# A change to a kernel

A Trainium2 kernel in Tile. Each change is traced through the code before it is run; then its result is given, and at the end why.

## The inputs

From the reference program:

~~~python
D_MODEL = 1024
BATCH = 1
SEQ = 2048
DEPTH = 2
DENSE_HEAD_DIM = 128
N_FOX_HEADS = 4
N_SB_HEADS = 4
FOX_W = N_FOX_HEADS * DENSE_HEAD_DIM
SB_W = N_SB_HEADS * DENSE_HEAD_DIM
EVEN_WIDTH = FOX_W + SB_W
EVEN_SIZES = (FOX_W, FOX_W, FOX_W, N_FOX_HEADS, SB_W, SB_W, SB_W, EVEN_WIDTH)
EVEN_IN = sum(EVEN_SIZES)
DIL_HEAD_DIM = 64
DILATED_PAIRS = ((128, 1), (512, 4), (2048, 16))
N_DIL_GROUPS = len(DILATED_PAIRS)
N_DIL_HEADS = 8
DIL_W = N_DIL_GROUPS * N_DIL_HEADS * DIL_HEAD_DIM
ODD_WIDTH = N_DIL_HEADS * DIL_HEAD_DIM
ODD_SIZES = (DIL_W, DIL_W, DIL_W, ODD_WIDTH)
ODD_IN = sum(ODD_SIZES)
Q_BLOCK = 128
RMS_EPS = 1e-6
N_EVEN = (DEPTH + 1) // 2
N_ODD = DEPTH // 2
kernel_name = "hybrid_fox_stickbreak_dilated_gated"
_drawn_inputs = setup_inputs
def setup_inputs(seed: int = 0) -> dict:
    key = jax.random.key(seed)
    ks = jax.random.split(key, 13)
    f32 = jnp.float32
    x = jax.random.normal(ks[0], (BATCH, SEQ, D_MODEL), f32)
    even_norm = 1.0 + 0.02 * jax.random.normal(ks[1], (N_EVEN, D_MODEL), f32)
    even_w_in = jax.random.normal(ks[2], (N_EVEN, D_MODEL, EVEN_IN), f32) * D_MODEL ** -0.5
    even_b_f = (jnp.linspace(1.0, 4.0, N_FOX_HEADS, dtype=f32)[None, :]
                + 0.1 * jax.random.normal(ks[3], (N_EVEN, N_FOX_HEADS), f32))
    even_q_gain = 1.0 + 0.02 * jax.random.normal(ks[4], (N_EVEN, DENSE_HEAD_DIM), f32)
    even_k_gain = 1.0 + 0.02 * jax.random.normal(ks[5], (N_EVEN, DENSE_HEAD_DIM), f32)
    even_w_out = jax.random.normal(ks[6], (N_EVEN, EVEN_WIDTH, D_MODEL), f32) * EVEN_WIDTH ** -0.5
    odd_norm = 1.0 + 0.02 * jax.random.normal(ks[7], (N_ODD, D_MODEL), f32)
    odd_w_in = jax.random.normal(ks[8], (N_ODD, D_MODEL, ODD_IN), f32) * D_MODEL ** -0.5
    odd_q_gain = 1.0 + 0.02 * jax.random.normal(ks[9], (N_ODD, DIL_HEAD_DIM), f32)
    odd_k_gain = 1.0 + 0.02 * jax.random.normal(ks[10], (N_ODD, DIL_HEAD_DIM), f32)
    odd_w_out = jax.random.normal(ks[11], (N_ODD, ODD_WIDTH, D_MODEL), f32) * ODD_WIDTH ** -0.5
    return {"x": x, "even_norm": even_norm, "even_w_in": even_w_in, "even_b_f": even_b_f,
            "even_q_gain": even_q_gain, "even_k_gain": even_k_gain, "even_w_out": even_w_out,
            "odd_norm": odd_norm, "odd_w_in": odd_w_in, "odd_q_gain": odd_q_gain,
            "odd_k_gain": odd_k_gain, "odd_w_out": odd_w_out}
def setup_inputs(seed=0):
    import zlib
    import numpy as np
    out = dict(_drawn_inputs(seed))
    spreads = {}
    factors = {'even_norm': 5.184,
     'even_q_gain': 8.0,
     'even_k_gain': 8.0,
     'odd_norm': 8.0,
     'odd_q_gain': 8.0,
     'odd_k_gain': 8.0}
    for name, (base, spread) in spreads.items():
        noise = np.random.default_rng([zlib.crc32(name.encode()), seed]).standard_normal(out[name].shape)
        drawn = base * np.exp(spread * noise) if base else spread * noise
        out[name] = __import__('jax').numpy.asarray(drawn.astype(out[name].dtype))
    for name, factor in factors.items():
        out[name] = (out[name] * factor).astype(out[name].dtype)
    return out
~~~

## The kernel

This version passes the check below.

~~~python
import itertools
from contextlib import ExitStack
import concourse.bass as bass
import concourse.tile as tile
from concourse import mybir
from concourse._compat import with_exitstack
F32 = mybir.dt.float32
F32R = mybir.dt.float32r
BF = mybir.dt.bfloat16
AF = mybir.ActivationFunctionType
OP = mybir.AluOpType
AX = mybir.AxisListType
PSUM = bass.MemoryType.PSUM
DRAM = bass.MemoryType.DRAM
P = 128
S = 2048
D = 1024
KT = D // P
CH = 512
NCH = S // CH
TPC = CH // P
NTT = S // P
EPS = 1e-6
NEG = -1e30
GROUPS = ((128, 1), (512, 4), (2048, 16))
HEADS = 8
HD = 64
HG = 4
HW = HG * HD
UW = HW + 2 * HG
TABLE = "natural_log_exp_and_others"
class K:
    def __init__(self, ctx, tc):
        self.tc, self.nc = tc, tc.nc
        pool = lambda c, **a: c.enter_context(tc.tile_pool(reuse_waits="tile", **a))
        self.pool = pool
        self.consts = pool(ctx, name="consts", bufs=1)
        self.small = pool(ctx, name="small", bufs=3)
        self.bigs = pool(ctx, name="big", bufs=8)
        self.wps = pool(ctx, name="wp", bufs=4)
        self.raws = pool(ctx, name="raw", bufs=4)
        self.ws = pool(ctx, name="w", bufs=1)
        self.hs = pool(ctx, name="h", bufs=1)
        self.cs = pool(ctx, name="c", bufs=4)
        self.psum = ctx.enter_context(tc.tile_pool(name="psum", bufs=1, space=PSUM))
        self.dram = ctx.enter_context(tc.tile_pool(name="scratch", bufs=1, space=DRAM))
    def table(self):
        self.tc.keep_in_program_order(self.nc.scalar.preload_act_table_set(TABLE))
    def big(self, shape, dt=F32, name="big"):
        return self.bigs.tile(shape, dt, name=name, tag="big")
    def w4(self, shape, dt=F32, name="w4", tag="x"):
        return self.ws.tile(shape, dt, name=name, tag=tag, bufs=XB if tag == "x" else 1)
    def c2(self, shape=(P, CH), dt=F32, name="c2", tag="c"):
        return self.cs.tile(list(shape), dt, name=name, tag=tag, bufs={"c": 4, "res": 4}.get(tag, 2))
    def ps(self, tag, name="ps"):
        return self.psum.tile([P, CH], F32, name=name, tag=tag, bufs=4)
    def split(self, hi, lo, src, hi_on="act", lo_on="dve", scale=None):
        nc = self.nc
        if scale is not None:
            nc.scalar.activation(hi, src, AF.Copy, scale=scale)
            nc.vector.scalar_tensor_tensor(lo, src, scale, hi.bitcast(F32), op0=OP.mult, op1=OP.subtract)
            return
        if hi_on == "act":
            nc.scalar.activation(hi, src, AF.Copy)
        elif hi_on == "pool":
            nc.gpsimd.tensor_scalar(hi, src, 1.0, 1.0, op0=OP.mult, op1=OP.mult)
        else:
            nc.vector.tensor_copy(hi, src)
        (nc.vector if lo_on == "dve" else nc.gpsimd).tensor_tensor(lo, src, hi.bitcast(F32), op=OP.subtract)
    def mm3(self, out, a, b, start, stop):
        mm = self.nc.tensor.matmul
        mm(out, a[0], b[0], start=start, stop=False)
        mm(out, a[0], b[1], start=False, stop=False)
        mm(out, a[1], b[0], start=False, stop=stop)
    def rstd(self, ss, n, width):
        nc, sm = self.nc, self.small
        ms = sm.tile([P, n], F32, name="ms", tag=f"ms{n}")
        nc.vector.tensor_scalar(ms, ss, 1.0 / width, EPS, op0=OP.mult, op1=OP.add)
        lg = sm.tile([P, n], F32, name="lg", tag=f"lg{n}")
        nc.scalar.activation(lg, ms, AF.Ln)
        r = sm.tile([P, n], F32, name="r", tag=f"r{n}")
        nc.scalar.activation(r, lg, AF.Exp, scale=-0.5)
        t = sm.tile([P, n], F32, name="t", tag=f"t{n}")
        nc.vector.tensor_tensor(t, r, r, op=OP.mult)
        nc.vector.tensor_tensor(t, t, ms, op=OP.mult)
        nc.vector.tensor_scalar(t, t, -0.5, 1.5, op0=OP.mult, op1=OP.add)
        r2 = sm.tile([P, n], F32, name="r2", tag=f"r2{n}")
        nc.vector.tensor_tensor(r2, r, t, op=OP.mult)
        return r2
    def norms(self, cs, n, width):
        nc = self.nc
        ss = self.small.tile([P, len(cs) * n], F32, name="ss", tag=f"ss{n}")
        for g, c in enumerate(cs):
            sq = self.c2([P, n, width], name="sq")
            nc.scalar.activation(sq.rearrange("p a b -> p (a b)"), c, AF.Square)
            nc.vector.tensor_reduce(ss[:, g * n:(g + 1) * n], sq, axis=AX.X, op=OP.add)
        return self.rstd(ss, len(cs) * n, width).rearrange("p (g n) -> p g n", g=len(cs))
    def normalise(self, x):
        nc = self.nc
        ss = self.small.tile([P, 1], F32, name="ssx")
        nc.scalar.activation(self.c2([P, D], BF, name="junk"), x, AF.Square, accum_out=ss)
        nc.scalar.activation(x, x, AF.Copy, scale=self.rstd(ss, 1, D))
    def transposed(self, x, gain, dst, done=None):
        for z in range(2):
            pt = self.ps("t")
            for j in range(4):
                self.nc.tensor.transpose(pt[:, j * P:(j + 1) * P], x[:, (z * 4 + j) * P:(z * 4 + j + 1) * P], self.ident)
            d = dst(z)
            for j in range(4):
                c = z * 4 + j
                self.nc.scalar.activation(d[:, j], pt[:, j * P:(j + 1) * P], AF.Copy, scale=gain[:, c:c + 1])
            if done:
                done(z, d)
    def transpose_to(self, T, src, t, gain):
        nc = self.nc
        x = self.w4([P, D], name="xt")
        nc.sync.dma_start(x, src[t * P:(t + 1) * P, :])
        yield
        self.normalise(x)
        yield
        self.transposed(x, gain, lambda z: self.c2([P, 4, P], name="te"),
                        lambda z, d: nc.sync.dma_start(T[:, z * 4:(z + 1) * 4, t * P:(t + 1) * P], d))
A11, A12, S2, S3, S1, A22, S4 = range(7)
ROUND = S // 2
URGENT = 100
XB = 3
class Weights:
    def __init__(self, k, panels):
        self.k, self.ready = k, []
        self.loads = ((w, seg, i, q) for i, (w, seg) in enumerate(panels) for q in ("11", "21", "12", "22"))
        self.raw = {}
        self.loaded = 0
        self.gen = self.prepare(panels)
    def load(self, upto):
        nc = self.k.nc
        while self.loaded < upto:
            self.loaded += 1
            nxt = next(self.loads, None)
            if nxt is None:
                return
            w, seg, i, q = nxt
            n = sum(c[1] for c in seg[0])
            raw = self.k.raws.tile([P, 4, n], F32, name="wraw", tag="raw")
            rows = slice(0, CH) if q[0] == "1" else slice(CH, D)
            at = 0
            for c0, m in seg[int(q[1]) - 1]:
                nc.sync.dma_start(raw[:, :, at:at + m], w[rows, c0:c0 + m].rearrange("(k p) n -> p k n", p=P))
                at += m
            self.raw[i, q] = raw
    def prepare(self, panels):
        k, nc = self.k, self.k.nc
        for i, (w, seg) in enumerate(panels):
            n = sum(c[1] for c in seg[0])
            self.load(4 * i + 4)
            b11, b21, b12, b22 = [self.raw.pop((i, q)) for q in ("11", "21", "12", "22")]
            tt = lambda e, o, x, y, op, s: e.tensor_tensor(o[:, s], x[:, s], y[:, s], op=op)
            for j, (src, work) in enumerate((
                (b11, ()), (b21, ()),
                (b11, ((nc.gpsimd, b12, b22, b12, OP.subtract), (nc.gpsimd, b11, b12, b11, OP.add))),
                (b12, ()),
                (b11, ((nc.gpsimd, b21, b21, b11, OP.subtract), (nc.gpsimd, b11, b22, b11, OP.subtract))),
                (b21, ()), (b22, ()),
            )):
                for h in range(2):
                    s = slice(2 * h, 2 * h + 2)
                    for args in work:
                        tt(*args, s)
                    t = k.wps.tile([P, 2, 2, n], F32R, name="wop", tag="wp")
                    k.split(t[:, :, 0], t[:, :, 1], src[:, s], "act", "pool" if j in (1, 3, 5) else "dve")
                    self.ready.append(t)
                    yield
                if j >= 3:
                    self.load(4 * i + 2 + j)
    def ahead(self, n):
        while len(self.ready) < n and next(self.gen, "end") != "end":
            pass
    def get(self):
        self.ahead(3)
        return self.ready.pop(0)
def panel(k, A, W, mode, emit, tick, after=None, n=256):
    nc = k.nc
    ng = 4 if n > 256 else 2
    pairs = 4 // ng
    width = CH if n == 256 else n
    def product(j):
        banks = [k.ps("s" if ng == 2 or j % 2 else "t") for _ in range(ng)]
        a = A[j]
        for h in range(2):
            w = W.get()
            for g, bank in enumerate(banks):
                for p in range(1 if mode == "d" else pairs):
                    t = slice((g * pairs + p) * P, (g * pairs + p + 1) * P)
                    for i in range(2):
                        kk = 2 * h + i
                        x = [a[:, kk, z] if mode == "d" else a[:, kk, z, t] for z in range(2)]
                        y = [w[:, i, z, g * P:(g + 1) * P] if mode == "d" else w[:, i, z] for z in range(2)]
                        out = bank if mode == "d" else bank[:, p * n:(p + 1) * n]
                        k.mm3(out, *((y, x) if mode == "d" else (x, y)), p == kk == 0, kk == 3 and (mode == "d" or p == pairs - 1))
            tick()
        if after:
            after(j)
        return [bank[:, :width] for bank in banks]
    def plus(out, x, y):
        with k.tc.high_priority(URGENT):
            for g in range(ng):
                nc.vector.tensor_tensor(out[g], x[g], y[g], op=OP.add)
    def result(block, half, x, y):
        cs = []
        for g in range(ng):
            c = k.c2(name="c", tag="res")[:, :width]
            with k.tc.high_priority(URGENT):
                nc.vector.tensor_tensor(c, x[g], y[g], op=OP.add)
            cs.append(c)
        emit(block, half, cs)
    def kept(name):
        t = k.w4([P, ng, width], name=name, tag=name)
        return [t[:, g] for g in range(ng)]
    u, u3 = kept("u"), kept("u3")
    y = product(A11)
    with k.tc.high_priority(URGENT):
        for g in range(ng):
            nc.scalar.activation(u[g], y[g], AF.Copy)
    result(0, 0, u, product(A12))
    plus(u, u, product(S2))
    plus(u3, u, product(S3))
    y = product(S1)
    result(1, 1, u3, y)
    plus(u, u, y)
    result(1, 0, u3, product(A22))
    result(0, 1, u, product(S4))
def left(k, T, r, A, staged=True):
    nc = k.nc
    tt = lambda o, a, b, op, e=None: (e or nc.vector).tensor_tensor(o, a, b, op=op)
    sub, plus = OP.subtract, OP.add
    def new(name):
        t = k.big([P, 4, 2, CH], F32R, name=name)
        A.append(t)
        return t
    def put(t, kk, src):
        k.split(t[:, kk, 0], t[:, kk, 1], src, "act", "dve")
    tags = itertools.cycle(("ld", "q", "pT") if staged else ("c",))
    def piece(block, kk):
        c = k.c2(name="lp", tag=next(tags))
        t0 = r * ROUND + block * CH
        nc.sync.dma_start(c, T[:, kk, t0:t0 + CH])
        return c
    half = lambda t, kk: [t[:, kk, z].bitcast(F32) for z in range(2)]
    if staged:
        F = k.big([P, KT, CH], name="stage")
        for z in range(2):
            nc.sync.dma_start(F[:, z * 4:(z + 1) * 4], T[:, z * 4:(z + 1) * 4, r * ROUND:r * ROUND + CH])
    for z, name in enumerate(("A11", "A12")):
        t = new(name)
        for kk in range(4):
            put(t, kk, F[:, z * 4 + kk] if staged else piece(0, z * 4 + kk))
        yield
    t = new("S2")
    for kk in range(4):
        l21, s = piece(1, kk), piece(1, 4 + kk)
        tt(s, l21, s, plus, nc.gpsimd if kk % 2 else None)
        if staged:
            tt(s, s, F[:, kk], sub)
            tt(F[:, 4 + kk], F[:, 4 + kk], s, sub, nc.gpsimd)
            tt(F[:, kk], F[:, kk], l21, sub, nc.gpsimd if kk % 2 else None)
        else:
            for h in half(A[A11], kk):
                tt(s, s, h, sub)
        put(t, kk, s)
    yield
    t = new("S3")
    for kk in range(4):
        if staged:
            s = F[:, kk]
        else:
            s = piece(1, kk)
            hi, lo = half(A[A11], kk)
            tt(s, hi, s, sub)
            tt(s, s, lo, plus)
        put(t, kk, s)
    yield
    t = new("S1")
    for kk in range(4):
        l21, s = piece(1, kk), piece(1, 4 + kk)
        tt(s, l21, s, plus, nc.gpsimd if kk % 2 else None)
        put(t, kk, s)
    yield
    t = new("A22")
    for kk in range(4):
        put(t, kk, piece(1, 4 + kk))
    yield
    t = new("S4")
    for kk in range(4):
        if staged:
            s = F[:, 4 + kk]
        else:
            s = k.c2(name="lp")
            hi, lo = half(A[A12], kk)
            h2, l2 = half(A[S2], kk)
            tt(s, hi, h2, sub)
            tt(s, s, lo, plus)
            tt(s, s, l2, sub)
        put(t, kk, s)
    yield
def left_direct(k, x, A):
    nc = k.nc
    tt = lambda o, a, b, op: nc.vector.tensor_tensor(o, a, b, op=op)
    def load(t):
        xt = k.w4([P, D], name="xt", tag={2: "u", 3: "u3"}.get(t, "x"))
        for z in range(2):
            nc.sync.dma_start(xt[:, z * CH:(z + 1) * CH], x[t * P:(t + 1) * P, z * CH:(z + 1) * CH])
        xs[t] = xt
    def tile(t, F):
        if TPC <= t + 2 < 2 * TPC:
            load(t + 2)
        i = slice(t % TPC * P, (t % TPC + 1) * P)
        xt = xs.pop(t)
        k.normalise(xt)
        k.transposed(xt, k.ge, lambda z: F[:, z * 4:(z + 1) * 4, i])
        return i
    def put(j, i, src, hi_on="pool"):
        k.split(A[j][:, :, 0, i], A[j][:, :, 1, i], src, hi_on, "dve")
    xs = {}
    for t in range(TPC):
        load(t)
    yield
    fa = k.big([P, KT, CH], name="fa")
    A.extend([None] * 7)
    new = lambda *js: [A.__setitem__(j, k.big([P, 4, 2, CH], F32R, name=f"A{j}")) for j in js]
    new(A11, A12)
    for t in range(TPC):
        i = tile(t, fa)
        put(A11, i, fa[:, :4, i])
        put(A12, i, fa[:, 4:, i])
    fb = k.big([P, KT, CH], name="fb")
    new(S2)
    for t in range(TPC):
        i = tile(TPC + t, fb)
        s = k.c2([P, 4, P], name="s2")
        tt(s, fb[:, :4, i], fb[:, 4:, i], OP.add)
        tt(s, s, fa[:, :4, i], OP.subtract)
        put(S2, i, s)
        tt(fa[:, 4:, i], fa[:, 4:, i], s, OP.subtract)
    for j, src in ((S3, fa[:, :4]), (S1, fb[:, :4]), (A22, fb[:, 4:]), (S4, fa[:, 4:])):
        new(j)
        for kk in range(4):
            if j == S3:
                tt(fa[:, kk], fa[:, kk], fb[:, kk], OP.subtract)
            if j == S1:
                tt(fb[:, kk], fb[:, kk], fb[:, 4 + kk], OP.add)
            k.split(A[j][:, kk, 0], A[j][:, kk, 1], src[:, kk], "act", "dve")
def constants(k, cp, even_norm, odd_norm, even_b_f, even_q_gain, even_k_gain, odd_q_gain, odd_k_gain):
    nc, cs = k.nc, k.consts
    jp = cp.tile([P, P], F32, name="jp", tag="c")
    nc.gpsimd.iota(jp, pattern=[[1, P]], base=0, channel_multiplier=-1,
                   allow_small_or_imprecise_dtypes=True)
    k.ident = cs.tile([P, P], F32, name="ident")
    nc.vector.tensor_scalar(k.ident, jp, 0.0, None, op0=OP.is_equal)
    k.identb = cs.tile([P, P], BF, name="identb")
    nc.vector.tensor_scalar(k.identb, jp, 0.0, None, op0=OP.is_equal)
    k.after = cs.tile([P, P], BF, name="after")
    nc.vector.tensor_scalar(k.after, jp, 0.0, NEG, op0=OP.is_gt, op1=OP.mult)
    k.notbefore = cs.tile([P, P], BF, name="notbefore")
    nc.vector.tensor_scalar(k.notbefore, jp, 0.0, NEG, op0=OP.is_ge, op1=OP.mult)
    k.blocks = cs.tile([P, P], F32, name="blocks")
    nc.gpsimd.memset(k.blocks, 0.0)
    for h in range(4):
        b = slice(h * 32, (h + 1) * 32)
        nc.vector.tensor_scalar(k.blocks[b, b], jp[b, b], 0.0, None, op0=OP.is_gt)
    with nc.allow_non_contiguous_dma(reason="small vectors"):
        for name, src in (("ge", even_norm), ("go", odd_norm)):
            t = cs.tile([P, KT], F32, name=name)
            nc.sync.dma_start(t, src.rearrange("o (k p) -> p (o k)", p=P))
            setattr(k, name, t)
        for name, src in (("gq", even_q_gain), ("gk", even_k_gain)):
            t = cs.tile([P, 1], F32, name=name)
            nc.sync.dma_start(t, src.rearrange("o p -> p o"))
            setattr(k, name, t)
        k.bf = cs.tile([P, 4], F32, name="bf")
        nc.sync.dma_start(k.bf, even_b_f.to_broadcast([P, 4]))
        for name, src in (("oq", odd_q_gain), ("ok", odd_k_gain)):
            t = cs.tile([P, HD], F32, name=name)
            nc.sync.dma_start(t, src.to_broadcast([P, HD]))
            setattr(k, name, t)
    nc.vector.tensor_scalar(k.gq, k.gq, float(P) ** -0.5, None, op0=OP.mult)
    nc.vector.scalar_tensor_tensor(k.oq, k.oq, float(HD) ** -0.5, k.ok, op0=OP.mult, op1=OP.mult)
    k.dist = cs.tile([P, 2, P], F32, name="dist")
    far = cp.tile([P, P], F32, name="far", tag="c")
    for b in range(2):
        nc.vector.tensor_scalar(far, jp, 0.0, -NEG, op0=OP.is_lt if b == 0 else OP.is_gt, op1=OP.mult)
        nc.vector.tensor_scalar(k.dist[:, b], jp, -1.0, float(P) * (1 - b), op0=OP.mult, op1=OP.add)
        nc.vector.tensor_tensor(k.dist[:, b], k.dist[:, b], far, op=OP.max)
def each(emit):
    def run(block, half, cs):
        for g, c in enumerate(cs):
            emit(block, half, g, c)
    return run
class Pace:
    def __init__(self):
        self.jobs, self.count, self.every = [], 0, 1
    def add(self, *gens):
        self.jobs.extend(gens)
    def step(self):
        while self.jobs:
            if next(self.jobs[0], "end") != "end":
                return
            self.jobs.pop(0)
    def __call__(self):
        self.count += 1
        if self.count % self.every == 0:
            self.step()
    def finish(self):
        while self.jobs:
            self.step()
def staggered(gens):
    gens, flight = iter(gens), []
    while True:
        flight = [g for g in flight if next(g, "end") != "end"]
        g = next(gens, None)
        if g is not None:
            next(g)
            flight.append(g)
        elif not flight:
            return
        yield
def even_projection(k, x, w, first, first_left):
    tc, nc = k.tc, k.nc
    c2, dr = k.c2, k.dram
    k.fT = {n: dr.tile([P, 4, 2, S], F32R, name=f"f{n}T") for n in "qk"}
    k.sT = {n: dr.tile([P, 4, 2, S], F32R, name=f"s{n}T") for n in "qk"}
    k.v = {n: dr.tile([S, 2, CH], F32R, name=f"{n}v") for n in "fs"}
    k.gT = dr.tile([P, 8, S], F32, name="gT")
    k.ncum = dr.tile([4, S], F32, name="ncum")
    k.mixT = dr.tile([P, 8, S], F32, name="mixT")
    T = dr.tile([P, KT, S], F32, name="hT0")
    y = k.consts.tile([P, 4, 32], F32, name="y")
    nc.gpsimd.memset(y, 0.0)
    r = 0
    ring, turn = [None], [0]
    def spare():
        turn[0] += 1
        return ring[0][:, turn[0] % KT]
    at = lambda block, g, n: r * ROUND + block * CH + g * n
    def qk_fox(dst, gain):
        def emit(block, half, cs):
            rs = k.norms(cs, 4, P)
            for g, src in enumerate(cs):
                one(block, half, g, src, rs[:, g])
        def one(block, half, g, src, rs):
            qn = src.rearrange("p (a b) -> p a b", a=4)
            nc.vector.tensor_tensor(qn, qn, rs.unsqueeze(2).to_broadcast([P, 4, P]), op=OP.mult)
            pt = k.ps("t")
            for pr in range(2):
                for h in range(2):
                    c = (h * 2 + pr) * P
                    nc.tensor.transpose(pt[:, c:c + P], qn[:, pr * 2 + h], k.ident)
            hl = [spare(), spare()]
            k.split(hl[0], hl[1], pt, scale=gain)
            t0 = at(block, g, 256)
            for z in range(2):
                nc.sync.dma_start(dst[:, half * 2:half * 2 + 2, z, t0:t0 + 256].bitcast(F32),
                                  hl[z].rearrange("p (h t) -> p h t", h=2).bitcast(F32))
        return emit
    def value(dst, logits=False):
        def emit(block, half, g, src):
            m = 1 if logits else 2
            t0 = at(block, g, m * P)
            hl = [spare()[:, :m * 256].rearrange("p (r c) -> p r c", r=m) for _ in range(2)]
            s = src[:, :m * 256].rearrange("p (r c) -> p r c", r=m)
            k.split(hl[0], hl[1], s)
            for z in range(2):
                nc.sync.dma_start(
                    dst[t0:t0 + m * P, z, half * 256:(half + 1) * 256].rearrange("(r p) c -> p r c", p=P).bitcast(F32),
                    hl[z].bitcast(F32))
            if logits:
                h = slice(half * 2, half * 2 + 2)
                nc.vector.tensor_tensor(y[:, h, t0 // P], src[:, 256:258], k.bf[:, h], op=OP.add)
        return each(emit)
    def qk_sb(dst):
        def emit(block, half, g, src):
            hl = [spare(), spare()]
            k.split(hl[0], hl[1], src)
            t0 = at(block, 0, 0)
            for z in range(2):
                nc.sync.dma_start(dst[:, half * 2 + g, z, t0:t0 + CH].bitcast(F32), hl[z].bitcast(F32))
        return each(emit)
    def gate(g0):
        def emit(block, half, g, src):
            e = c2(name="g")
            nc.scalar.activation(e, src, AF.Silu)
            t0 = at(block, 0, 0)
            nc.sync.dma_start(k.gT[:, g0 + half * 2 + g, t0:t0 + CH], e)
        return each(emit)
    def forget():
        a = c2([P, 4, 32], name="ya")
        v = slice(0, NTT)
        nc.gpsimd.memset(a, 0.0)
        nc.scalar.activation(a[:, :, v], y[:, :, v], AF.Abs)
        nc.scalar.activation(a[:, :, v], a[:, :, v], AF.Exp, scale=-1.0)
        nc.scalar.activation(a[:, :, v], a[:, :, v], AF.Ln, bias=1.0)
        nc.vector.tensor_scalar(y[:, :, v], y[:, :, v], -1.0, 0.0, op0=OP.mult, op1=OP.max)
        nc.vector.tensor_tensor(a[:, :, v], a[:, :, v], y[:, :, v], op=OP.add)
        pt = k.ps("t")
        nc.tensor.transpose(pt[:, :P], a.rearrange("p h t -> p (h t)"), k.ident)
        cum = c2([P, P], name="cum")
        nc.vector.tensor_copy(cum, pt[:, :P])
        nc.vector.tensor_tensor_scan(cum, cum, cum, 0.0, OP.add, OP.bypass)
        po = k.ps("t")
        nc.tensor.matmul(po[:, :1], k.blocks, cum[:, P - 1:P], start=True, stop=True)
        off = k.small.tile([P, 1], F32, name="off")
        nc.vector.tensor_copy(off, po[:, :1])
        nc.vector.tensor_scalar(cum, cum, off, None, op0=OP.add)
        for h in range(4):
            nc.sync.dma_start(k.ncum[h].rearrange("(t p) -> t p", p=P), cum[h * 32:h * 32 + NTT])
    plain = lambda c0: [[(c0, 256)], [(c0 + 256, 256)]]
    kinds = [
        ("sq", plain(1540), "d", qk_sb(k.sT["q"])),
        ("sk", plain(2052), "d", qk_sb(k.sT["k"])),
        ("sv", plain(2564), "t", value(k.v["s"])),
        ("fv", [[(1024, 256), (1536, 2)], [(1280, 256), (1538, 2)]], "t", value(k.v["f"], True)),
        ("fk", plain(512), "t", qk_fox(k.fT["k"], k.gk)),
        ("fq", plain(0), "t", qk_fox(k.fT["q"], k.gq)),
        ("g0", plain(3076), "d", gate(0)),
        ("g1", plain(3588), "d", gate(4)),
    ]
    W = Weights(k, [(w, seg) for _ in range(2) for _, seg, _, _ in kinds])
    W.ahead(1)
    for _ in first:
        pass
    A = first_left
    tick = Pace()
    tick.every = 2
    for r in range(2):
        B = []
        nxt = left(k, T, 1, B)
        ring[0] = k.big([P, KT, CH], F32R, name="ring")
        for name, seg, mode, emit in kinds:
            if r == 0 and name == "sk":
                tick.add(staggered(k.transpose_to(T, x, t, k.ge) for t in range(TPC * 2, NTT)))
            last = r == 0 and name == "g1"
            panel(k, A, W, mode, emit, tick, (lambda j: next(nxt)) if last else None,
                  258 if name == "fv" else 256)
            if r == 1 and name == "fv":
                forget()
        A = B
def merged(*gens):
    live = [[g, n, 0] for g, n in gens]
    while live:
        live.sort(key=lambda e: (e[2] + 0.5) / e[1])
        e = live[0]
        if next(e[0], "end") == "end":
            live.remove(e)
        e[2] += 1
def even_attention(k, tail):
    tc, nc = k.tc, k.nc
    c2 = k.c2
    scale = float(P) ** -0.5
    heads, bias = {}, {}
    def load_head(kind, h):
        T, V = (k.fT, k.v["f"]) if kind == "f" else (k.sT, k.v["s"])
        kt = k.big([P, 4, 2, CH], F32R, name="kt")
        vt = k.big([P, 4, 2, TPC, P], F32R, name="vt")
        def chunk(c):
            s = slice(c * CH, (c + 1) * CH)
            nc.sync.dma_start(kt[:, c].bitcast(F32), T["k"][:, h, :, s].bitcast(F32))
            for z in range(2):
                nc.sync.dma_start(vt[:, c, z].bitcast(F32),
                                  V[s, z, h * P:(h + 1) * P].rearrange("(j p) d -> p j d", p=P).bitcast(F32))
        heads[kind, h] = kt, vt
        return chunk
    def load_q(kind, h, u):
        T = k.fT if kind == "f" else k.sT
        if kind == "f" and u % 2 == 0:
            c = u // 2
            bias[h, c] = c2(name="bias")
            nc.sync.dma_start(bias[h, c], k.ncum[h:h + 1, c * CH:(c + 1) * CH].to_broadcast([P, CH]))
        q = c2([P, 2, 2 * P], F32R, name="qT", tag="q")
        nc.sync.dma_start(q.bitcast(F32), T["q"][:, h, :, u * 2 * P:(u + 1) * 2 * P].bitcast(F32))
        return q
    def qk(kind, h, u, q, tile):
        kt, vt = heads[kind, h]
        c = u // 2
        for i in range(2):
            rows = tile[:, i]
            a = [q[:, z, i * P:(i + 1) * P] for z in range(2)]
            nk = (u * 2 + i + 1) * P
            carry = None
            for kc in range(c, -1, -1):
                n = CH if kc < c else nk - c * CH
                ps = k.ps("s")
                k.mm3(ps[:, :n], a, [kt[:, kc, z, :n] for z in range(2)], True, kc < c)
                if kc == c:
                    nc.tensor.matmul(ps[:, n - P:n], k.identb, k.after if kind == "f" else k.notbefore,
                                     start=False, stop=True)
                dst = rows[:, kc * CH:kc * CH + n]
                if kind == "f":
                    m = k.small.tile([P, 1], F32, name="m")
                    nc.vector.tensor_tensor_reduce(
                        out=dst, in0=ps[:, :n], in1=bias[h, kc][:, :n], op0=OP.add, op1=OP.max,
                        scale=1.0, scalar=3.0 * NEG if carry is None else carry, accum_out=m)
                    carry = m
                else:
                    o = c2(name="omb", tag="res")
                    nc.scalar.activation(o[:, :n], ps[:, :n], AF.Sigmoid, scale=-scale)
                    nc.scalar.activation(dst, ps[:, :n], AF.Sigmoid, scale=scale)
                    oo = o[:, :n]
                    nc.vector.tensor_tensor_scan(oo[:, ::-1], oo[:, ::-1], oo[:, ::-1],
                                                 1.0 if carry is None else carry, OP.mult, OP.bypass)
                    nc.gpsimd.tensor_tensor(dst[:, :n - 1], dst[:, :n - 1], o[:, 1:n], op=OP.mult)
                    if carry is not None:
                        nc.vector.tensor_tensor(dst[:, n - 1:n], dst[:, n - 1:n], carry, op=OP.mult)
                    carry = o[:, 0:1]
                yield
            if kind == "f":
                nm = k.small.tile([P, 1], F32, name="nm")
                nc.vector.tensor_scalar(nm, carry, -1.0, None, op0=OP.mult)
                den = k.small.tile([P, 2], F32, name="den")
                cuts = [(b, min(b + 2 * CH, nk)) for b in range(0, nk, 2 * CH)]
                for z, (b, e) in enumerate(cuts):
                    nc.scalar.activation(rows[:, b:e], rows[:, b:e], AF.Exp, bias=nm,
                                         accum_out=den[:, z:z + 1])
                if len(cuts) == 2:
                    nc.vector.tensor_tensor(den[:, :1], den[:, :1], den[:, 1:], op=OP.add)
                rd = k.small.tile([P, 1], F32, name="rd")
                nc.vector.reciprocal(rd, den[:, :1])
                for b, e in cuts:
                    nc.gpsimd.tensor_scalar(rows[:, b:e], rows[:, b:e], rd, 1.0, op0=OP.mult, op1=OP.mult)
    def pv(kind, h, u, rows):
        vt = heads[kind, h][1]
        po = k.ps("s")
        gt = c2([P, 2 * P], name="gate", tag="pT")
        m = (0 if kind == "f" else 4) + h
        cols = slice(u * 2 * P, (u + 1) * 2 * P)
        nc.sync.dma_start(gt, k.gT[:, m, cols])
        def transposed(jj):
            pt = k.ps("t")
            hl = k.wps.tile([P, 2, 2, 2 * P], F32R, name="pT", tag="wp")
            for jx in range(2):
                for i in range(jx if jj == u else 0, 2):
                    nc.tensor.transpose(pt[:, (jx * 2 + i) * P:(jx * 2 + i + 1) * P],
                                        rows[:, i, (jj * 2 + jx) * P:(jj * 2 + jx + 1) * P], k.ident)
            flat = [hl[:, z].rearrange("p j t -> p (j t)") for z in range(2)]
            for s in (slice(0, 2 * P), slice(3 * P, 4 * P)) if jj == u else (slice(0, 4 * P),):
                k.split(flat[0][:, s], flat[1][:, s], pt[:, s])
            return hl
        ready = transposed(0)
        for jj in range(u + 1):
            yield
            hl = ready
            if jj < u:
                ready = transposed(jj + 1)
            for jx in range(2):
                j = jj * 2 + jx
                i0 = P if jj == u and jx else 0
                a = [vt[:, j // TPC, z, j % TPC] for z in range(2)]
                k.mm3(po[:, i0:2 * P], a, [hl[:, z, jx, i0:] for z in range(2)], j == 0, j == 2 * u + 1)
        nc.vector.tensor_tensor(gt, po[:, :2 * P], gt, op=OP.mult)
        nc.sync.dma_start(k.mixT[:, m, cols], gt)
    k.table()
    k.bias = k.dram.tile([3, 2, P, HG, 2, P], F32, name="biases")
    def slopes(g, hf):
        t = k.w4([P, HG, 2, P], name="slopes")
        for h in range(HG):
            slope = 2.0 ** (-8.0 * (g * HEADS + hf * HG + h + 1) / (3 * HEADS))
            nc.gpsimd.tensor_scalar(t[:, h], k.dist, -slope32(slope) * GROUPS[g][1], 1.0, op0=OP.mult, op1=OP.mult)
        nc.sync.dma_start(k.bias[g, hf], t)
    NU = NTT // 2
    units = [(kind, h, u) for kind in "fs" for h in range(4) for u in range(NU)]
    order = [(kind, h) for kind in "fs" for h in range(4)]
    chunk = load_head(*order[0])
    chunk(0)
    q = load_q(*units[0])
    for c in range(1, NCH):
        chunk(c)
    past = []
    for n, (kind, h, u) in enumerate(units):
        rows = k.big([P, 2, S], name="rows")
        gens = [(qk(kind, h, u, q, rows), 2 * (u // 2 + 1))]
        if n + 1 < len(units):
            q = load_q(*units[n + 1])
        nxt = order.index((kind, h)) + 1
        if u == 1 and nxt <= 6:
            slopes((nxt - 1) // 2, (nxt - 1) % 2)
        if nxt < len(order) and u >= 3:
            if u == 3:
                chunk = load_head(*order[nxt])
            else:
                chunk(u - 4)
        if len(past) == 2:
            v = past.pop(0)
            gens.append((pv(*v[0], v[1]), v[0][2] + 1))
        merged(*gens)
        past.append(((kind, h, u), rows))
    tail()
    for v in past:
        merged((pv(*v[0], v[1]), 1))
def odd_layer(k, x, x1, even_w_out, w_in, w_out, out):
    tc, nc = k.tc, k.nc
    c2, dr = k.c2, k.dram
    T = dr.tile([P, KT, S], F32, name="hT1")
    plain = lambda c0: [[(c0, 256)], [(c0 + 256, 256)]]
    outs = [(even_w_out, plain(n * CH)) for n in range(2)]
    rounds = [[(n, g) for g in gs for n in "qkv"] + [("gate", 0)] for gs in ((1, 0, 2), (2, 1, 0))]
    cols = lambda n, g: plain(3 * 1536 if n == "gate" else "qkv".index(n) * 1536 + g * 512)
    W = Weights(k, outs * 2 + [(w_in, cols(*j)) for js in rounds for j in js])
    A = []
    yield W, (left(k, k.mixT, 0, A))
    tick = Pace()
    def residual(r, n):
        def emit(block, half, g, src):
            t0 = r * ROUND + block * CH + g * 256
            c0 = n * CH + half * 256
            view = lambda d: d[t0:t0 + 256, c0:c0 + 256].rearrange("(r p) c -> p r c", p=P)
            a = c2([P, 2, 256], name="x1t")
            nc.sync.dma_start(a, view(x))
            nc.vector.tensor_tensor(a, src.rearrange("p (r c) -> p r c", r=2), a, op=OP.add)
            nc.sync.dma_start(view(x1), a)
        return each(emit)
    for r in range(2):
        B = []
        nxt = left(k, k.mixT, 1, B) if r == 0 else left(k, T, 0, B)
        for n in range(2):
            panel(k, A, W, "t", residual(r, n), tick, (lambda j: next(nxt)) if n == 1 else None)
            if r == 1 and n == 0:
                tick.finish()
        A = B
        tick.add(staggered([k.transpose_to(T, x1, t, k.go) for t in range(r * 8, r * 8 + 8)]))
    qk = [dr.tile([S, 2, 2, HW], F32, name=f"qk{g}") for g in range(3)]
    vv = [dr.tile([S, 2, HW], F32, name=f"vv{g}") for g in range(3)]
    uu = dr.tile([S, 3, 2, UW], F32, name="uu")
    gg = dr.tile([S, 2, HW], F32, name="gg")
    def emitter(r, name, grp):
        def emit(block, half, cs):
            n = 2 * HG
            if name in "qk":
                rs = k.norms(cs, n, HD)
            for g, c in enumerate(cs):
                t0 = r * ROUND + block * CH + g * 256
                rows = lambda d: d[t0:t0 + 256].rearrange("(r p) c -> p r c", p=P)
                if name == "v":
                    dst = vv[grp][:, half]
                elif name == "gate":
                    e = c2(name="e")
                    nc.vector.tensor_scalar(e, c, -80.0, None, op0=OP.max)
                    nc.scalar.activation(e, e, AF.Exp, scale=-1.0)
                    nc.scalar.activation(e, e, AF.Ln, bias=1.0)
                    nc.scalar.activation(e, e, AF.Exp, scale=-1.0)
                    nc.vector.tensor_tensor(c, c, e, op=OP.mult)
                    dst = gg[:, half]
                else:
                    v = c.rearrange("p (a b) -> p a b", a=n)
                    nc.vector.tensor_tensor(v, v, rs[:, g].unsqueeze(2).to_broadcast([P, n, HD]), op=OP.mult)
                    if name == "q":
                        nc.gpsimd.tensor_tensor(v, v, k.oq.unsqueeze(1).to_broadcast([P, n, HD]), op=OP.mult)
                    dst = qk[grp][:, half, "qk".index(name)]
                nc.sync.dma_start(rows(dst), c.rearrange("p (r c) -> p r c", r=2))
        return emit
    box = k.big([P, 4, HG, 2, P], F32R, name="box")
    bias = box[:, 0].bitcast(F32)
    values = [box[:, 3].bitcast(F32).rearrange("p a b c -> p (a b c)")[:, i * HW:(i + 1) * HW] for i in range(4)]
    values += [k.hs.tile([P, HW], F32, name=f"v{i}") for i in range(2)]
    ring = box[:, 1:3].rearrange("p x a b c -> p (x a b c)").rearrange("p (z h s t) -> p z h s t", z=2, h=2, s=4)
    turn = [0]
    def attention(g, hf, rs, ns):
        dil = GROUPS[g][1]
        fresh = []
        def slopes():
            nc.sync.dma_start(bias, k.bias[g, hf])
            fresh.append(g)
        qkv = qk[g][:, hf].rearrange("(m d) z c -> d m z c", d=dil)
        vvv = vv[g][:, hf].rearrange("(m d) c -> d m c", d=dil)
        uuv = uu.rearrange("(m d) g f c -> d m g f c", d=dil)
        def load(r, n):
            ld = c2([P, 2, HW], name="ld", tag="ld")
            nc.sync.dma_start(ld, qkv[r, n * P:(n + 1) * P])
            turn[0] += 1
            v = values[turn[0] % 6]
            nc.sync.dma_start(v, vvv[r, n * P:(n + 1) * P])
            return ld, turn[0]
        def transposed(ld, zs):
            pt = k.ps("t")
            for z in zs:
                for hp in range(2):
                    nc.tensor.transpose(pt[:, (z * 2 + hp) * P:(z * 2 + hp + 1) * P],
                                        ld[:, z, hp * P:(hp + 1) * P], k.ident)
            return pt
        def keys(s, pt):
            k.split(ring[:, 0, :, s], ring[:, 1, :, s], pt[:, 2 * P:].rearrange("p (a b) -> p a b", a=2))
        def unit(r, n):
            if n and n == ns[0]:
                ld, at = load(r, n - 1)
                keys(at % 4, transposed(ld, (1,)))
            ld, at = load(r, n)
            nk = 1 if n == 0 else 2
            s = at % 4
            blocks = slice(s, s + 1) if n == 0 else slice(0, 4, 3) if s == 0 else slice(s - 1, s + 1)
            vs = [values[(at - b) % 6] for b in range(nk)]
            if s:
                vs.reverse()
            yield
            pt = transposed(ld, (0, 1))
            q = c2([P, 2, 2, P], F32R, name="q", tag="q")
            k.split(q[:, 0].rearrange("p a b -> p (a b)"), q[:, 1].rearrange("p a b -> p (a b)"), pt[:, :2 * P])
            keys(s, pt)
            yield
            if not fresh:
                slopes()
            row = k.w4([P, 2, 2, 2, P], name="row")
            ot = k.hs.tile([P, UW], F32, name="ot", tag="ot", bufs=4)
            nm = k.small.tile([P, HG], F32, name="nm4")
            sp = [k.ps("t" if busy[0] else "s").rearrange("p (h a b) -> p h a b", h=2, a=2) for _ in range(2)]
            for hp in range(2):
                for i, (za, zb) in enumerate(((0, 0), (0, 1), (1, 0))):
                    for e in range(2):
                        pr = slice(e * HD, (e + 1) * HD)
                        nc.tensor.matmul(sp[e][:, hp, :nk], q[pr, za, hp], ring[pr, zb, hp, blocks],
                                         start=i == 0, stop=i == 2)
            for hp in range(2):
                for e in range(2):
                    h = hp * 2 + e
                    b = bias[:, h, 1:] if n == 0 else bias[:, h] if s else bias[:, h, ::-1]
                    nc.vector.tensor_tensor_reduce(
                        out=row[:, hp, e, :nk], in0=sp[e][:, hp, :nk], in1=b,
                        op0=OP.add, op1=OP.max, scale=1.0, scalar=100.0 * NEG,
                        accum_out=ot[:, HW + h:HW + h + 1])
            nc.vector.tensor_scalar(nm, ot[:, HW:HW + HG], -1.0, None, op0=OP.mult)
            for h in range(HG):
                nc.scalar.activation(row[:, h // 2, h % 2, :nk], row[:, h // 2, h % 2, :nk], AF.Exp,
                                     bias=nm[:, h:h + 1], accum_out=ot[:, HW + HG + h:HW + HG + h + 1])
            yield
            pTs = []
            for hp in range(2):
                pp = k.ps("t")
                for e in range(2):
                    for b in range(nk):
                        nc.tensor.transpose(pp[:, (e * nk + b) * P:(e * nk + b + 1) * P], row[:, hp, e, b], k.ident)
                pT = c2([P, 2, nk, P], name="pT", tag="pT")
                nc.scalar.activation(pT.rearrange("p a b c -> p (a b c)"), pp[:, :2 * nk * P], AF.Copy)
                pTs.append(pT)
            yield
            po = k.ps("t")
            for hp, pT in enumerate(pTs):
                for b in range(nk):
                    for e in range(2):
                        h = hp * 2 + e
                        nc.tensor.matmul(po[e * HD:(e + 1) * HD, hp * P:(hp + 1) * P],
                                         vs[b][:, h * HD:(h + 1) * HD], pT[:, e, b],
                                         start=b == 0, stop=b == nk - 1)
            uT = k.hs.tile([P, 2, P], F32, name="uT", tag="uT", bufs=1)
            nc.scalar.activation(uT.rearrange("p a b -> p (a b)"), po[:, :2 * P], AF.Copy)
            yield
            pu = k.ps("t")
            for hp in range(2):
                nc.tensor.transpose(pu[:, hp * P:(hp + 1) * P], uT[:, hp], k.ident)
            nc.scalar.activation(ot[:, :HW], pu[:, :HW], AF.Copy)
            nc.sync.dma_start(uuv[r, n * P:(n + 1) * P, g, hf], ot)
            done[0] += 1
        for r in rs:
            for n in ns:
                yield unit(r, n)
    running, queue, busy, done = {}, [], [True], [0]
    def step():
        stages = dict(running)
        running.clear()
        for at in (1, 2, 3, 4, 3):
            if at in stages and next(stages[at], "end") != "end":
                running[at + 1] = stages[at]
        while queue:
            u = next(queue[0], None)
            if u is None:
                queue.pop(0)
                continue
            next(u)
            running[1] = u
            return
    for r in range(2):
        B = []
        nxt = left(k, T, 1, B, False)
        for i, (name, grp) in enumerate(rounds[r]):
            rate = 3.5 if r == 0 or i < 3 else 1.1
            count = [0.0]
            def beat():
                tick()
                count[0] += 1
                if count[0] >= rate:
                    count[0] -= rate
                    step()
            last = r == 0 and name == "gate"
            panel(k, A, W, "t", emitter(r, name, grp), beat, (lambda j: next(nxt)) if last else None)
            if r == 0 and i == 2:
                tick.finish()
            if name == "v":
                nblk = S // GROUPS[grp][1] // P
                if nblk == 1:
                    if r == 1:
                        queue.extend(attention(grp, hf, range(16), range(1)) for hf in range(2))
                else:
                    ns = range(r * nblk // 2, (r + 1) * nblk // 2)
                    queue.extend(attention(grp, hf, range(GROUPS[grp][1]), ns) for hf in range(2))
        A = B
    busy[0] = False
    ws = []
    for n in range(2):
        t = k.big([P, 4, 2, CH], F32R, name="wof")
        for kk in range(0, 4, 2):
            raw = k.raws.tile([P, 2, CH], F32, name="wraw", tag="raw")
            nc.sync.dma_start(raw, w_out[kk * P:(kk + 2) * P, n * CH:(n + 1) * CH].rearrange("(k p) n -> p k n", p=P))
            k.split(t[:, kk:kk + 2, 0], t[:, kk:kk + 2, 1], raw, "pool", "dve")
        ws.append(t)
    def final(t):
        rows = slice(t * P, (t + 1) * P)
        whole = k.big([P, 4096], name="fin")
        u = whole[:, :6 * UW].rearrange("p (g f c) -> p g f c", g=3, f=2)
        gt = whole[:, 1600:1600 + 512]
        xx = whole[:, 2112:2112 + D]
        nc.sync.dma_start(u, uu[rows])
        nc.sync.dma_start(gt, gg[rows].rearrange("p f c -> p (f c)"))
        nc.sync.dma_start(xx, x1[rows, :])
        yield
        sm = k.small
        m, den = u[:, :, :, HW:HW + HG], u[:, :, :, HW + HG:]
        top = sm.tile([P, 2, HG], F32, name="top")
        nc.vector.tensor_tensor(top, m[:, 0], m[:, 1], op=OP.max)
        nc.vector.tensor_tensor(top, top, m[:, 2], op=OP.max)
        wt = sm.tile([P, 3, 2, HG], F32, name="wt3")
        nc.vector.tensor_tensor(wt, m, top.unsqueeze(1).to_broadcast([P, 3, 2, HG]), op=OP.subtract)
        nc.scalar.activation(wt, wt, AF.Exp)
        de = sm.tile([P, 3, 2, HG], F32, name="de")
        nc.vector.tensor_tensor(de, wt, den, op=OP.mult)
        sd = sm.tile([P, 2, HG], F32, name="sd")
        nc.vector.tensor_tensor(sd, de[:, 0], de[:, 1], op=OP.add)
        nc.vector.tensor_tensor(sd, sd, de[:, 2], op=OP.add)
        nc.vector.reciprocal(sd, sd)
        nc.vector.tensor_tensor(wt, wt, sd.unsqueeze(1).to_broadcast([P, 3, 2, HG]), op=OP.mult)
        for g in range(3):
            v = u[:, g, :, :HW].rearrange("p f (h d) -> p f h d", h=HG)
            nc.vector.tensor_tensor(v, v, wt[:, g].unsqueeze(3).to_broadcast([P, 2, HG, HD]), op=OP.mult)
        mg = [u[:, g, :, :HW] for g in range(3)]
        nc.gpsimd.tensor_tensor(mg[0], mg[0], mg[1], op=OP.add)
        nc.gpsimd.tensor_tensor(mg[0], mg[0], mg[2], op=OP.add)
        nc.vector.tensor_tensor(mg[0], mg[0], gt.rearrange("p (f c) -> p f c", f=2), op=OP.mult)
        yield
        pt = k.ps("t")
        for kk in range(4):
            nc.tensor.transpose(pt[:, kk * P:(kk + 1) * P], mg[0][:, kk // 2, kk % 2 * P:(kk % 2 + 1) * P], k.ident)
        hl = [c2(dt=F32R, name="mhl") for _ in range(2)]
        k.split(hl[0], hl[1], pt)
        yield
        for n in range(2):
            acc = k.ps("s")
            col = slice(n * CH, (n + 1) * CH)
            for kk in range(4):
                k.mm3(acc, [hl[z][:, kk * P:(kk + 1) * P] for z in range(2)],
                      [ws[n][:, kk, z] for z in range(2)], kk == 0, kk == 3)
            nc.vector.tensor_tensor(xx[:, col], acc, xx[:, col], op=OP.add)
        nc.sync.dma_start(out[rows, :], xx)
    rest, flight = list(range(NTT)), []
    def finals():
        flight[:] = [f for f in flight if next(f, "end") != "end"]
        t = rest[0] if rest else None
        if t is not None and done[0] >= (64 if t < NTT // 2 else 88 + t - NTT // 2 + 1):
            flight.append(final(rest.pop(0)))
            next(flight[-1])
    while queue or running or rest or flight:
        step()
        finals()
def slope32(v):
    import numpy as np
    return float(np.float32(v))
@with_exitstack
def tile_hybrid_trunk(ctx, tc, x, even_norm, even_w_in, even_b_f, even_q_gain, even_k_gain, even_w_out,
                      odd_norm, odd_w_in, odd_q_gain, odd_k_gain, odd_w_out, out):
    k = K(ctx, tc)
    k.table()
    x1 = k.dram.tile([S, D], F32, name="x1d")
    A = []
    first = left_direct(k, x[0], A)
    next(first)
    constants(k, k.cs, even_norm, odd_norm, even_b_f, even_q_gain, even_k_gain, odd_q_gain, odd_k_gain)
    even_projection(k, x[0], even_w_in[0], first, A)
    odd = odd_layer(k, x[0], x1, even_w_out[0], odd_w_in[0], odd_w_out[0], out[0])
    W, first = next(odd)
    def tail():
        W.ahead(1)
        next(first)
    even_attention(k, tail)
    for _ in first:
        pass
    k.table()
    next(odd, None)
_INS = ["x", "even_norm", "even_w_in", "even_b_f", "even_q_gain", "even_k_gain", "even_w_out",
        "odd_norm", "odd_w_in", "odd_q_gain", "odd_k_gain", "odd_w_out"]
_OUTS = [((1, S, D), "float32")]
def kernel(**inputs):
    import numpy as _np
    import concourse.bacc as _bacc
    import concourse.tile as _tile
    from concourse import mybir as _mybir
    from concourse.bass_utils import run_bass_kernel_spmd as _run
    nc = _bacc.Bacc("TRN2", target_bir_lowering=False, num_devices=1, dynamic_dma_scratch_size=512)
    arrays, args = {}, []
    for name in _INS:
        a = _np.ascontiguousarray(inputs[name])
        arrays[f"in_{name}_dram"] = a
        args.append(nc.dram_tensor(f"in_{name}_dram", a.shape, _mybir.dt.from_np(a.dtype), kind="ExternalInput").ap())
    for i, (shape, dtype) in enumerate(_OUTS):
        dt = _mybir.dt.from_np(_np.dtype(dtype))
        args.append(nc.dram_tensor(f"out_{i}_dram", shape, dt, kind="ExternalOutput").ap())
    with _tile.TileContext(nc, schedule_with_timeline_sim=True) as tc:
        tile_hybrid_trunk(tc, *args)
    r = _run(nc, [arrays], core_ids=[0])
    return r.results[0]["out_0_dram"]
~~~

## The check

Each version is built for the chip and then run in the instruction-level simulator with its race detector on. The run must end, and the outputs must be finite and agree with the reference within bounds. A version can fail by a data race, a semaphore race, a deadlock, NaN or inf, wrong values, a read of memory that it has not written, or a refusal by the build. The simulator fills memory that was never written with NaN and refuses most reads of bytes that still belong to an earlier tile. Tile gives a tile its slot at its first write; tiles of one tag take their slots in the order in which the code first writes them, while other ready work may be reordered; a deadlock over slots is found when the kernel is built.

## Change 1, to the kernel above

~~~diff
--- before.py
+++ after.py
@@ -418,7 +418,7 @@
         g = next(gens, None)
         if g is not None:
             next(g)
-            flight.append(g)
+            flight.insert(0, g)
         elif not flight:
             return
         yield
@@ -723,7 +723,7 @@
             if r == 1 and n == 0:
                 tick.finish()
         A = B
-        tick.add(staggered([k.transpose_to(T, x1, t, k.go) for t in range(r * 8, r * 8 + 8)]))
+        tick.add(staggered([k.transpose_to(T, x1, r * 8 + t, k.go) for t in (4, 5, 6, 7, 0, 1, 2, 3)]))
     qk = [dr.tile([S, 2, 2, HW], F32, name=f"qk{g}") for g in range(3)]
     vv = [dr.tile([S, 2, HW], F32, name=f"vv{g}") for g in range(3)]
     uu = dr.tile([S, 3, 2, UW], F32, name="uu")
~~~

### Trace

1. Hunk 1: `flight.insert(0, g)` reverses the order in which `staggered` advances its live generators. It touches `x`, `c`, the small statistics tags and PSUM tag `t` in the even and odd calls. Hunk 2: the odd call visits rows `r * 8 + t` with t in (4, 5, 6, 7, 0, 1, 2, 3). It touches reads of `x1` and writes of `T` (hT1).

2. Does each generator still receive each of its stages once? `transpose_to` loads `xt`, yields, normalises, yields, then transposes and ends. Step 1: g0 loads, flight [g0]. Step 2: g0 normalises, g1 loads, flight [g1, g0]. Step 3: g1 normalises, g0 transposes and drops out of the comprehension, g2 loads, flight [g2, g1]. Middle step 6: g4 normalises, g3 finishes, g5 loads. Step 8: g7 loads. Step 9: g7 normalises, g6 finishes; step 10: g7 finishes, flight is empty and `elif not flight: return` fires. Only the order of stages 2 and 3 within one step is swapped.

3. Tag `x` has `XB = 3` slots. In step n the load of g_n is still emitted last, after the last reads of g_{n-2}. The load of g_{n-1} needs the slot of g_{n-4}, whose transposes were emitted in step n-2. No load waits on a reader emitted after it.

4. Tag `c` has 4 slots. The order per step was te, te, junk and is now junk, te, te. Can junk hold te back in a cycle? Junk needs the `xt` load of g_{n-1}, emitted one step earlier, and is released after its own Square. Each te is released by its store to `T`, emitted in the same stage. Neither awaits a later tile, so the chain ends.

5. The statistics tags have 3 bufs, and `self.rstd(ss, 1, D)` is consumed inside `normalise`, before the next yield. g_{n-2} has already scaled its own `x` in place, so its transposes read normalised data although g_{n-1} is normalised first. Different `xt` tiles are involved.

6. PSUM `t`: four banks. Even call: the jobs join at `sk` with `tick.every = 2`. A panel has 7 products of 2 ticks, hence 7 steps; ten steps end inside `sv`, before the 258-wide `fv`, the panel that puts even-numbered products on `t`. `sk` and `sv` have ng = 2 and their banks are `s`. Odd call: all panels have n = 256, so products again use `s`. For its bank a `pt` waits only for the readers of earlier `pt` tiles.

7. Hunk 2 coverage: for r = 0 the tiles are 4..7, 0..3; for r = 1 they are 12..15, 8..11. Each of the 16 appears once, and both `src[t * P:(t + 1) * P, :]` and `T[..., t * P:(t + 1) * P]` follow the same t, so no columns swap.

8. Are the `x1` rows written before the first read? The jobs are added after the `for n in range(2)` loop, when all blocks and halves of round r have been emitted by `residual`. Rows of block 1 have their last write in `result(1, 0, ...)`, before `result(0, 1, ...)`; starting with t = 4 reads the earlier finished block. `x1` is a tile of the DRAM pool, so its store and load carry tracked dependencies. The Trainium skill's DMA page says queue order does not order dependent DMAs; here it is the generated semaphore wait that does.

9. Are `T` columns complete when read? Round 0: 14 ticks in r = 1, n = 0 exceed ten steps, and `if r == 1 and n == 0: tick.finish()` drains the rest. `left(k, T, 0, B)` first advances in panel n = 1. Round 1: the jobs run in the first panels of `rounds[0]`; `if r == 0 and i == 2: tick.finish()` drains them, while `left(k, T, 1, B, False)` first advances at `gate`, the tenth. The even `T` is read by `left` only in `g1`, after `sv`.

10. Could attention rows on tag `x` interleave with the `xt` tiles? `queue.extend` comes after that `tick.finish()` for i = 2, so no row precedes the last `xt`. In r = 1, n = 0 the `x1t` tiles share `c` with te, but read x and write other `x1` rows; each frees after its own store.

11. Arithmetic per row is unchanged, and no shape, engine or operand changes. The riskiest access is the load of rows 512..639 of `x1` first instead of rows 0..127; it is closed by the placement of `tick.add` after both residual panels and by the tracked DRAM tile. The column-order risk in `T` is closed by the two `tick.finish()` lines. No fault was found, so the forecast is that the run ends with matching outputs.

Verdict before the run: it passes the check (chance of passing: 96 in 100).

### Result

The version passed the check.

## Why change 1 passed

A near version produced NaN or inf:

~~~text
NonfiniteError: x1d_85 has 131072 nan elements, 100%
~~~

From that version to this one:

~~~diff
--- before.py
+++ after.py
@@ -724,5 +724,5 @@
                 tick.finish()
         A = B
-        tick.add(staggered(k.transpose_to(T, x1, r * 8 + t, k.go) for t in (4, 5, 6, 7, 0, 1, 2, 3)))
+        tick.add(staggered([k.transpose_to(T, x1, r * 8 + t, k.go) for t in (4, 5, 6, 7, 0, 1, 2, 3)]))
     qk = [dr.tile([S, 2, 2, HW], F32, name=f"qk{g}") for g in range(3)]
     vv = [dr.tile([S, 2, HW], F32, name=f"vv{g}") for g in range(3)]
~~~

The deciding rule comes from Python and the code: a generator expression looks up a free name such as `r` when each element is drawn, while a list comprehension makes every call at once. `transpose_to` is itself a generator, so calling it runs nothing but binds its argument `t`. The square brackets in `staggered([k.transpose_to(T, x1, r * 8 + t, k.go) for t in ...])` therefore fix tiles 4..7, 0..3 while `r` is 0.

The jobs added at the end of round 0 run only at the ticks of round 1's first panel. In the near version the first draw happened there with `r` already 1, so t = 4 gave tile 12, rows 1536 to 1663 of `x1`. Round 1's `residual` had not written them. The message fits: `x1d_85` with 131072 elements, 100% NaN, is 128 x 1024, one whole tile of `x1`; which tile it was is not printed, so tile 12 is read from the code.

With the list, round 0 reads rows 0 to 1023, already emitted by its two residual panels, and `tick.finish()` drains the jobs before `left(k, T, 0, B)` advances. The reversed order inside `staggered` leaves each tile's load, normalise and transpose stages in sequence.

On a chip. No chip run of this version is shown, and a pass in the simulator leaves that open.

The trace in hindsight. The forecast was right, but the trace never examined when `r` is read. Step 8 came nearest: it placed the first reads at t = 4 in a finished block, which silently assumes round 0's `r`. Step 11 says the risk "is closed by the placement of `tick.add` after both residual panels and by the tracked DRAM tile"; both also stand in the near version, which read unwritten rows, so the list brackets are the missing closure. Steps 3 and 4 count steps from 0 where step 2 counts from 1; from 0 their relations recount correctly. The ten steps, 14 ticks and 16 tiles also recount correctly. The pass settles the doubts about slots and banks for the simulator's run.

To carry over. When a change rewrites a comprehension whose generators are run later by a paced queue, check whether each loop variable in its arguments is bound when the job is added or looked up when it is drawn, and recompute the first tile read at that moment.
